# Two-layer conditioned transformer with convolution, mLSTM, latent attention and MLP

A Trainium2 kernel in Tile, and a series of changes to it. Each change is traced through the code, then its result is given.

The kernel runs `DEPTH` = 2 layers over ten token tiles of 128 rows, eight of the sequence and two of the context. `ada_steps` turns the conditioning vector into shifts and scales in `self.mod` and gate rows in the DRAM tile `self.gd`, and at layer 0 the steps of its rounds 1 and 2 are interleaved with `p1_mlstm` by `tick`. `out_proj` gates and normalizes each token tile and stores a residual row tile `xr` in `xr_d`; `next_stream` transposes the normalized rows into the next matmul operand, with those transposes paced behind other matmuls through `self.held`. `mlp` walks 16 blocks of hidden units over the token groups, sums into `acc` tiles, multiplies by `g2` and adds `xr` at block `NB - 2`. Tile orders all engines by tracked accesses and by the slots of each tag, and `after` adds order-only edges.

## The inputs

The reference program's inputs, by name, type and shape:

~~~text
x: float32 [1, 1024, 1024]
c: float32 [1, 1024]
ctx: float32 [1, 256, 1024]
c_ctx: float32 [1024]
w_ada: float32 [2, 1024, 6144]
b_ada: float32 [2, 6144]
w_in: float32 [2, 1024, 1968]
g_qn: float32 [2, 256]
w_uq: float32 [2, 256, 768]
g_kvn: float32 [2, 128]
w_ukv: float32 [2, 128, 1024]
conv_w: float32 [2, 31, 256]
conv_b: float32 [2, 256]
conv_ln_g: float32 [2, 256]
conv_ln_b: float32 [2, 256]
b_gates: float32 [2, 16]
ml_norm_g: float32 [2, 256]
w_out: float32 [2, 1024, 1024]
ln1_g: float32 [2, 1024]
ln1_b: float32 [2, 1024]
w_mlp1: float32 [2, 1024, 4096]
b_mlp1: float32 [2, 4096]
w_mlp2: float32 [2, 4096, 1024]
b_mlp2: float32 [2, 1024]
ln2_g: float32 [2, 1024]
ln2_b: float32 [2, 1024]
~~~

## The kernel

This version passes the check below. Parts that the changes do not touch are left out, as marked.

~~~python
import numpy as np
import concourse.bass as bass
import concourse.tile as tile
from concourse import mybir
from concourse.masks import make_identity
F32 = mybir.dt.float32
F32R = mybir.dt.float32r
BF16 = mybir.dt.bfloat16
I32 = mybir.dt.int32
AF = mybir.ActivationFunctionType
ALU = mybir.AluOpType
AX = mybir.AxisListType
PSUM = bass.MemoryType.PSUM
DRAM = bass.MemoryType.DRAM
P = 128
D = 1024
SEQ = 1024
CTX = 256
NTOK = SEQ + CTX
NT = NTOK // P
NLT = SEQ // P
DEPTH = 2
DFF = 4096
KT = D // P
HEADS = 8
ALPHA = float((2 * DEPTH) ** 0.25)
LN_EPS = 1e-5
RMS_EPS = 1e-6
GROUPS = ((0, 512), (512, 512), (1024, 256))
COL_CONV, COL_MQ, COL_MK, COL_MV, COL_MO, COL_CQ = 0, 512, 768, 1024, 1296, 1552
FM_GQ, FM_GKV, FM_CW, FM_CB, FM_CLG, FM_CLB, FM_MLG = 0, 2, 3, 65, 67, 69, 71
FM_L1G, FM_L1B, FM_L2G, FM_L2B, FM_B1 = 73, 81, 89, 97, 105
FM_N = 137
ZL = 15 + SEQ + 15 + CTX + 15
CTX_OFF = SEQ + 15
class Kern:
    def __init__(self, tc, a, out, dbg=None, depth=DEPTH, stop=None):
        self.tc, self.nc, self.a, self.out = tc, tc.nc, a, out
        self.dbg = dbg or {}
        self.stop = stop
        self.depth = depth
        self.held = []
    def dump(self, name, ap):
        if name in self.dbg:
            self.nc.sync.dma_start(self.dbg[name], ap)
    def pool(self, name, bufs=1, side="left", space=None):
        kw = {"space": space} if space is not None else {"side": side}
        return self.tc.alloc_tile_pool(name=name, bufs=bufs, **kw)
    def after(self, ins, prev):
        self.tc.add_manual_dep(ins.ins, prev.ins.name, mybir.DependencyInfo(
            mybir.DependencyClass.NoSync, mybir.DependencyReason.DATA), reason="pace")
        return ins
    def release_held(self, prev, n=1):
        for _ in range(min(n, len(self.held))):
            for ins in self.held.pop(0):
                self.after(ins, prev)
    def mm3(self, ps, lh, ll, rh, rl, first, last):
        mm = self.nc.tensor.matmul
        mm(ps, lh, rh, start=first, stop=False)
        mm(ps, lh, rl, start=False, stop=False)
        return mm(ps, ll, rh, start=False, stop=last)
    def copy(self, eng, out, in_):
        nc = self.nc
        if eng == "act":
            return nc.scalar.copy(out, in_)
        if eng == "pool":
            return nc.gpsimd.tensor_scalar(out, in_, 1.0, 0.0, ALU.mult, ALU.add)
        return nc.vector.tensor_copy(out, in_)
    def split(self, hi, lo, src, eng="act", lo_eng="dve"):
        h = self.copy(eng, hi, src)
        e = self.nc.gpsimd if lo_eng == "pool" else self.nc.vector
        return h, e.tensor_tensor(lo, src, hi.bitcast(F32), ALU.subtract)
    def rsqrt(self, pool, out, x, scale, eps, n):
        nc = self.nc
        p = out.shape[0]
        v = pool.tile([P, n], F32, name="rs_v", tag="rs_v")[:p]
        t = pool.tile([P, n], F32, name="rs_t", tag="rs_t")[:p]
        nc.vector.tensor_scalar(v, x, scale, eps, ALU.mult, ALU.add)
        nc.vector.tensor_scalar(out.bitcast(I32), v.bitcast(I32), -0.5, float(0x5F3759DF), ALU.mult, ALU.add)
        for _ in range(3):
            nc.vector.tensor_tensor(t, out, out, ALU.mult)
            nc.vector.scalar_tensor_tensor(t, t, -0.5, v, ALU.mult, ALU.mult)
            ins = nc.vector.scalar_tensor_tensor(out, t, 1.5, out, ALU.add, ALU.mult)
        return ins
    def setup(self):
        nc, tc, a = self.nc, self.tc, self.a
        self.cp = self.pool("const")
        cp = self.cp
        self.ident = cp.tile([P, P], F32, name="ident")
        make_identity(nc, self.ident)
        self.dr = self.tc.alloc_tile_pool(name="dram", bufs=1, space=DRAM)
        self.sil = cp.tile([P, KT, 32], F32, name="sil")
        nc.gpsimd.memset(self.sil, 0.0)
        cs = cp.tile([P, KT, 2], F32, name="cs")
        th = self.sil[:, :, 0:2]
        nc.sync.dma_start(cs, a["csT"])
        nc.scalar.activation(th, cs, AF.Tanh, scale=0.5)
        nc.vector.tensor_scalar(cs, cs, 0.5, None, ALU.mult)
        nc.vector.scalar_tensor_tensor(self.sil[:, :, 0:2], th, 1.0, cs, ALU.add, ALU.mult)
        self.fm = {}
        self.mod = {}
        self.gd = {}
        for l in range(self.depth):
            f = cp.tile([P, FM_N], F32, name=f"fm{l}")
            nc.sync.dma_start(f, a["fm"][l])
            nc.vector.tensor_scalar(f[:, FM_CW:FM_CW + 62], f[:, FM_CW:FM_CW + 62], 0.5, None, ALU.mult)
            nc.vector.tensor_scalar(f[:, FM_CLG:FM_CLG + 4], f[:, FM_CLG:FM_CLG + 4], 0.5, None, ALU.mult)
            self.fm[l] = f
            self.mod[l] = {n: cp.tile([P, KT, 2], F32, name=f"{n}_{l}") for n in ("sh1", "sc1", "sh2", "sc2")}
            self.gd[l] = self.dr.tile([2, 2, D], F32, name=f"gd{l}")
    def ada_steps(self, l, rounds, raw_pool, ps, sm_pool, bufs, sm_tag="ada_bs"):
        nc, a = self.nc, self.a
        items = [(r, k, hf) for r in rounds for k in range(KT) for hf in range(2)]
        raw, acc = {}, {}
        def load(i):
            if i < len(items):
                r, k, hf = items[i]
                raw[i] = raw_pool.tile([P, 1024], F32, name="wada", tag="wada", bufs=bufs)
                nc.sync.dma_start(raw[i], a["w_ada"][l, r, k, :, hf * 1024:(hf + 1) * 1024])
        def step(i):
            if i == 0:
                for j in range(bufs):
                    load(j)
            r, k, hf = items[i]
            if k == 0 and hf == 0:
                acc[r] = ps.tile([P, 512], F32, name=f"ada{l}{r}", tag="aux")
            w = raw.pop(i)
            for jj in range(2):
                j = hf * 2 + jj
                nc.tensor.matmul(acc[r][32 * j:32 * j + 32], self.sil[:, k], w[:, jj * 512:(jj + 1) * 512],
                                 start=(k == 0), stop=(k == KT - 1))
            load(i + bufs)
            if k == KT - 1 and hf == 1:
                fin(r)
        def fin(r):
            bs = sm_pool.tile([P, 2, 512], F32, name="ada_bs", tag=sm_tag, bufs=1)
            b, s = bs[:, 0], bs[:, 1]
            for j in range(4):
                nc.sync.dma_start(b[32 * j:32 * j + 32], a["b_ada"][l, r, j][None, :].to_broadcast([32, 512]))
            nc.vector.tensor_tensor(s, acc[r], b, ALU.add)
            names = (("sh1", "sh1", "sc1", "sc1"), (0, 0, "sh2", "sh2"), ("sc2", "sc2", 1, 1))[r]
            pt = ps.tile([P, 4, P], F32, name=f"adat{l}{r}", tag="aux")
            for i in range(4):
                nc.tensor.transpose(pt[:, i], s[:, i * P:(i + 1) * P], self.ident)
            for j in range(4):
                n = names[j]
                if isinstance(n, str):
                    half = j % 2
                    dst = self.mod[l][n][:, half * 4:half * 4 + 4]
                    nc.vector.tensor_scalar(dst, pt[:, :, 32 * j:32 * j + 2], 1.0 if n[:2] == "sc" else 0.0, None, ALU.add)
                else:
                    nc.sync.dma_start(self.gd[l][n, :, (j % 2) * 512:(j % 2) * 512 + 512], s[32 * j:32 * j + 2])
        return [lambda i=i: step(i) for i in range(len(items))]
    def alloc_x(self, pool):
        return [pool.tile([P, NT, KT, P], F32R, name=f"x_{s}", tag=f"x{s[0]}") for s in ("hi", "lo")]
    def x_grp(self, x, gi, s, k):
        t0, n = GROUPS[gi]
        return x[s][:, t0 // P:(t0 + n) // P, k]
    def put_u(self, x, gi, k, src, sc, sh, tmp):
        n = GROUPS[gi][1]
        f = tmp.tile([P, 512], F32, name="u_f", tag="u_f", bufs=2)[:, :n]
        self.nc.vector.tensor_scalar(f, src, sc, sh, ALU.mult, ALU.add)
        self.split(self.x_grp(x, gi, 0, k), self.x_grp(x, gi, 1, k), f.rearrange("p (t c) -> p t c", c=P),
                   "act", "pool" if k % 3 == 0 else "dve")
    def make_u0(self, u, tmp):
        nc, a = self.nc, self.a
        m = self.mod[0]
        for gi, (t0, n) in enumerate(GROUPS):
            r = 0 if gi < 2 else 1
            for kk in range(0, KT, 4):
                x = tmp.tile([P, 4, 512], F32, name="xraw", tag="xraw", bufs=2)[:, :, :n]
                nc.sync.dma_start(x, a["xT"][:, kk:kk + 4, t0:t0 + n])
                for k in range(kk, kk + 4):
                    self.put_u(u, gi, k, x[:, k - kk], m["sc1"][:, k, r:r + 1], m["sh1"][:, k, r:r + 1], tmp)
    def load_w(self, pool, src, c0, n, tag="w"):
        nc = self.nc
        res = []
        for kk in range(0, KT, 4):
            raw = pool.tile([P, 4, 272], F32, name="w_raw", tag=tag + "raw", bufs=2)[:, :, :n]
            nc.sync.dma_start(raw, src[:, kk:kk + 4, c0:c0 + n])
            hi = pool.tile([P, 4, 272], F32R, name="w_hi", tag=tag + "hl", bufs=4)[:, :, :n]
            lo = pool.tile([P, 4, 272], F32R, name="w_lo", tag=tag + "hl", bufs=4)[:, :, :n]
# ... lines 183 to 185 left out
    def proj_fm(self, ps, w, c, u, gi, release=0):
        n = GROUPS[gi][1]
        for k in range(KT):
            wh, wl = w[k // 4]
            ins = self.mm3(ps[:, :n], wh[:, k % 4, c:c + P], wl[:, k % 4, c:c + P],
                           self.x_grp(u, gi, 0, k), self.x_grp(u, gi, 1, k), k == 0, k == KT - 1)
            self.release_held(ins, release)
    def proj_tm(self, ps, w, c, n, u, t):
        for k in range(KT):
            wh, wl = w[k // 4]
            self.mm3(ps[:, :n], u[0][:, t, k], u[1][:, t, k],
                     wh[:, k % 4, c:c + n], wl[:, k % 4, c:c + n], k == 0, k == KT - 1)
    def p1_mlstm(self, l, u, last, ps, wp, hk, ml, steps):
        nc, a = self.nc, self.a
        src = a["w_in"][l]
        steps = list(steps)
        def tick(n=1):
            for _ in range(n):
                if steps:
                    steps.pop(0)()
        self.mqT = ml.tile([P, 2, NTOK], F32, name="mqT")
        w = self.load_w(wp, src, COL_MQ, 256)
        for gi in range(2 if last else 3):
            for j in range(2):
                t0, n = GROUPS[gi]
                pq = ps.tile([P, 512], F32, name="mq_ps", tag="pj")
                self.proj_fm(pq, w, P * j, u, gi, int(gi == 1 and j == 0))
                nc.scalar.copy(self.mqT[:, j, t0:t0 + n], pq[:, :n])
        self.mk = hk.tile([P, NT, 256], F32, name="mk")
        w = self.load_w(wp, src, COL_MK, 256)
        for t in range(NT):
            pk = ps.tile([P, 512], F32, name="mk_ps", tag="pj")
            self.proj_tm(pk, w, 0, 256, u, t)
            nc.scalar.activation(self.mk[:, t], pk[:, :256], AF.Copy, scale=0.125)
            tick(2)
        self.v1 = ml.tile([P, NT, 4, 65], F32, name="v1")
        nc.gpsimd.memset(self.v1[:, :, :, 64:65], 1.0)
        self.xli = ml.tile([P, P], F32, name="xli")
        self.xz = ml.tile([P, P], F32, name="xz")
        nc.gpsimd.memset(self.xli, 0.0)
        nc.gpsimd.memset(self.xz, 0.0)
        bg = ml.tile([P, 16], F32, name="bg")
        nc.sync.dma_start(bg, a["b_gates"][l][None, :].to_broadcast([P, 16]))
        bgv = bg.rearrange("p (d i h) -> p d i h", d=2, i=2)
        w = self.load_w(wp, src, COL_MV, 272)
        for t in range(NT):
            pv = ps.tile([P, 512], F32, name="mv_ps", tag="pj")
            self.proj_tm(pv, w, 0, 272, u, t)
            pg = pv[:, 256:272].rearrange("p (d i h) -> p d i h", d=2, i=2)
            for i, x in enumerate((self.xli, self.xz)):
                nc.vector.tensor_tensor(x.rearrange("p (d c) -> p d c", d=2)[:, :, t * 4:t * 4 + 4], pg[:, :, i], bgv[:, :, i], ALU.add)
            nc.scalar.copy(self.v1[:, t, :, 0:64], pv[:, :256].rearrange("p (h d) -> p h d", h=4))
            tick(2)
        tick(len(steps))
    def residual_steps(self, l, pool):
        nc = self.nc
        st = {}
        def step(t):
            if t == 0:
                for n, i in (("g", 2), ("b", 3)):
                    st[n] = self.bcast(pool, self.a["rows"][l - 1, i], "ln2" + n, "ln2" + n)
                    nc.gpsimd.tensor_scalar(st[n], st[n], ALPHA, 0.0, ALU.mult, ALU.add)
            xt = pool.tile([P, D], F32, name="x_aff", tag="x_aff", bufs=2)
            nc.sync.dma_start(xt, self.x_d[t * P:(t + 1) * P])
            nc.gpsimd.tensor_tensor(xt, xt, st["g"], ALU.mult)
            nc.gpsimd.tensor_tensor(xt, xt, st["b"], ALU.add)
            nc.sync.dma_start(self.x_d[t * P:(t + 1) * P], xt)
        return [lambda t=t: step(t) for t in range(NLT)]
    def p1_conv(self, l, u, last, ps, wp, tmp):
        nc = self.nc
        zt = self.zt
        for p0, n in ((0, 15), (15 + SEQ, 15), (30 + SEQ + CTX, 15)):
            nc.gpsimd.memset(zt[:, :, p0:p0 + n], 0.0)
        for j in range(2):
            w = self.load_w(wp, self.a["w_in"][l], COL_CONV + 256 * j, 256)
            for gi in range(2 if last else 3):
                n = GROUPS[gi][1]
                pa = ps.tile([P, 512], F32, name="conv_a", tag="pj")
                self.proj_fm(pa, w, 0, u, gi)
                pg = ps.tile([P, 512], F32, name="conv_g", tag="pj")
                self.proj_fm(pg, w, P, u, gi)
                th = tmp.tile([P, 512], F32, name="glu_th", tag="glu_th")[:, :n]
                nc.scalar.activation(th, pg[:, :n], AF.Tanh, scale=0.5)
                o = 15 + GROUPS[gi][0] + (15 if gi == 2 else 0)
                nc.vector.scalar_tensor_tensor(zt[:, j, o:o + n], th, 1.0, pa[:, :n], ALU.add, ALU.mult)
    def p1_mla(self, l, u, last, ps, wp, raw):
        nc = self.nc
        nto = NLT if last else NT
        self.cq = raw.tile([P, NT, 416], F32, name="cq")
        self.ssq = raw.tile([P, NT, 2], F32, name="ssq")
        nc.gpsimd.memset(self.ssq, 1.0)
        for c0, n, q, ts in ((0, 256, 256, nto), (256, 160, 128, NT)):
            w = self.load_w(wp, self.a["w_in"][l], COL_CQ + c0, n)
            for t in range(ts):
                pc = ps.tile([P, 512], F32, name="cq_ps", tag="pj")
                self.proj_tm(pc, w, 0, n, u, t)
                nc.scalar.copy(self.cq[:, t, c0:c0 + n], pc[:, :n])
                jk = raw.tile([P, 256], F32, name="sq_junk", tag="sq_junk", bufs=2)
                nc.scalar.activation(jk[:, :q], pc[:, :q], AF.Square, accum_out=self.ssq[:, t, c0 // 256:c0 // 256 + 1])
    def conv_steps(self, l, last, ps, acc, tp, pool):
# ... lines 286 to 291 left out
        def tap(t, dve, pool_):
            for j in range(2):
# ... lines 294 to 300 left out
                else:
                    for c0 in range(0, nz, 656):
                        c = slice(c0, min(nz, c0 + 656))
                        m = tp.tile([P, 656], F32, name="tap", tag="tap")[:, :c.stop - c0]
# ... lines 305 to 310 left out
        st = pool.tile([P, NT, 6], F32, name="c_st")
        mv = pool.tile([P, NT, 2], F32, name="c_mv")
        rs = pool.tile([P, NT], F32, name="c_rs")
        off = lambda t: t * P + (15 if t >= NLT else 0)
        def fwd(t0):
            pt = ps.tile([P, 2, 2, P], F32, name="ct_ps", tag="aux")
# ... lines 317 to 324 left out
        def norm():
            self.rsqrt(pool, rs[:, :nt], mv[:, :nt, 1], 1.0, LN_EPS, nt)
            for t in range(nt):
                nc.vector.tensor_scalar(ct[:, t], ct[:, t], mv[:, t, 0:1], rs[:, t:t + 1], ALU.subtract, ALU.mult)
        def back(t0, j):
            pt = ps.tile([P, 256], F32, name="cb_ps", tag="aux")
            for i in range(2):
                nc.tensor.transpose(pt[:, i * P:(i + 1) * P], ct[:, t0 + i, j * P:(j + 1) * P], self.ident)
            v = pool.tile([P, 2, 256], F32, name="c_v", tag="c_v")
            nc.scalar.activation(v[:, 0], pt, AF.Identity, scale=f[:, FM_CLG + j:FM_CLG + j + 1], bias=f[:, FM_CLB + j:FM_CLB + j + 1])
            nc.scalar.activation(v[:, 1], v[:, 0], AF.Tanh)
            nc.vector.scalar_tensor_tensor(v[:, 0], v[:, 1], 1.0, v[:, 0], ALU.add, ALU.mult)
            self.spill(pool, 4 + j, t0, v[:, 0])
        wait = lambda: None
        post += [wait] * 3
        for t0 in range(0, nt, 2):
# ... lines 341 to 347 left out
    def spill(self, pool, c, t0, src):
        nc = self.nc
        hl = pool.tile([P, 2, 256], F32R, name="sp", tag="sp")
        self.split(hl[:, 0], hl[:, 1], src, "pool", "pool")
        for s in range(2):
            nc.sync.dma_start(self.cat_d[s][:, t0:t0 + 2, c], hl[:, s].bitcast(F32).rearrange("p (t c) -> p t c", c=P))
    def mlstm_gates(self, ps, gp, sm):
        nc = self.nc
        t1 = sm.tile([P, P], F32, name="g_t1")
        nc.scalar.activation(t1, self.xz, AF.Abs)
        nc.scalar.activation(t1, t1, AF.Tanh, scale=0.5)
        half = sm.tile([P, 1], F32, name="g_half")
# ... lines 360 to 362 left out
        pr = ps.tile([P, 2, P], F32, name="g_pr", tag="aux")
        nc.tensor.transpose(pr[:, 0], self.xli, self.ident)
        nc.tensor.transpose(pr[:, 1], self.xz, self.ident)
        g = sm.tile([P, 2, P], F32, name="g_rows")
        nc.vector.tensor_copy(g, pr)
        zero = sm.tile([P, P], F32, name="g_zero")
        nc.gpsimd.memset(zero, 0.0)
        b = sm.tile([P, P], F32, name="g_b")
        cm = sm.tile([P, P], F32, name="g_cm")
        ar = sm.tile([P, P], F32, name="g_a")
# ... lines 373 to 379 left out
        ab = sm.tile([P, 2], F32, name="g_ab")
# ... lines 381 to 383 left out
        pa = ps.tile([P, 2, P], F32, name="g_pa", tag="aux")
        for q in range(2):
            nc.tensor.matmul(pa[0:1, q], ab[:, q:q + 1], self.ident, start=True, stop=True)
        row = sm.tile([1, 2, P], F32, name="g_row")
        nc.vector.tensor_copy(row, pa[0:1])
        mo = sm.tile([1, P], F32, name="g_mo")
        ms = sm.tile([1, P], F32, name="g_ms")
# ... lines 391 to 401 left out
        pm = ps.tile([P, 2, P], F32, name="g_pm", tag="aux")
        nc.tensor.matmul(pm[:, 0, 0:1], ms, self.ident[0:1, 0:1], start=True, stop=True)
        mc = sm.tile([P, 4], F32, name="g_mc")
# ... lines 405 to 409 left out
        md = self.dr.tile([P, P], F32, name="md", tag="md")
        nc.sync.dma_start(md, cm)
        self.md = md
        q = sm.tile([P, 3, P], F32, name="g_q")
# ... lines 414 to 417 left out
        pq = ps.tile([P, 4, P], F32, name="g_pq", tag="aux")
        for i, x in enumerate((ar, q[:, 0], q[:, 1], q[:, 2])):
            nc.tensor.transpose(pq[:, i], x, self.ident)
        y = gp.tile([P, 4, P], F32, name="g_y")
# ... lines 422 to 424 left out
        pd = ps.tile([P, 2, P], F32, name="g_pd", tag="aux")
        nc.tensor.matmul(pd[0:1, 0], mc[:, 3:4], self.ident, start=True, stop=True)
        dr = sm.tile([1, P], F32, name="g_dr")
        nc.vector.tensor_copy(dr, pd[0:1, 0])
        sel = sm.tile([1, 2, P], F32, name="g_sel")
# ... lines 430 to 433 left out
        pb = ps.tile([P, 64], F32, name="g_pb", tag="aux")
        for e in range(2):
            nc.tensor.matmul(pb, sel[:, e], drv[:, e], start=(e == 0), stop=(e == 1))
        self.dec = gp.tile([P, 64], F32, name="g_dec")
        nc.vector.tensor_copy(self.dec, pb)
    def mlstm(self, l, last, ps, ml, wk):
        nc = self.nc
        nto = NLT if last else NT
        C = wk.tile([P, NT, 2, 2, 65], F32, name="C")
# ... lines 443 to 445 left out
        for t in (8, 9, 0, 7, 1, 6, 2, 5, 3, 4):
            pu = ps.tile([P, 2, 2, 65], F32, name="u_ps", tag="aux")
            wv = wk.tile([P, 4, 2, 65], F32, name="wv", tag="wv", bufs=2)
# ... lines 449 to 463 left out
        H = self.mk.rearrange("p t (h d) -> p t h d", h=4)
        kts = []
        for j in range(2):
            kT = wk.tile([P, NTOK], F32, name="kT", tag="kT", bufs=2)
            for t0 in range(0, nto, 4):
                n = min(4, nto - t0)
                pt = ps.tile([P, 4, P], F32, name="kt_ps", tag="aux")
# ... lines 471 to 475 left out
        for h in range(4):
            e, j = h % 2, h // 2
            rows = slice(64 * e, 64 * e + 64)
            ST = wk.tile([P, NT, P], F32, name="ST", tag="ST")
            for t0 in range(0, nto, 4):
                n = min(4, nto - t0)
                pt = ps.tile([P, 4, P], F32, name="st_ps", tag="aux")
# ... lines 483 to 487 left out
            for d in range(2):
                W = wk.tile([P, NT, P], F32, name="W", tag="W", bufs=2)[:, :nto]
# ... lines 490 to 496 left out
            num = wk.tile([P, NT, 2, 65], F32, name="num", tag="num")
            for t in range(nto):
                po = ps.tile([P, 2, 2, 65], F32, name="o_ps", tag="mm")
# ... lines 500 to 507 left out
            dn = wk.tile([P, NT, 2], F32, name="dn", tag="dn")[:, :nto]
# ... lines 509 to 514 left out
    def mlstm_out(self, l, u, last, pm, ps, wp, A1, wk):
# ... lines 516 to 518 left out
        H = self.mk
        w = self.load_w(wp, self.a["w_in"][l], COL_MO, 256)
        def finish(t0, hold=False):
            for j in range(2):
                if hold:
                    self.held.append([])
                pt = ps.tile([P, 256], F32, name="ho_ps", tag="mm" if hold else "aux")
# ... lines 526 to 529 left out
                v = A1.tile([P, 256], F32, name="h_v", tag="h_v")
                nc.scalar.activation(v, pt, AF.Copy, scale=f[:, FM_MLG + j:FM_MLG + j + 1])
                self.spill(A1, 6 + j, t0, v)
        for t0 in range(0, nto, 2):
            for t in (t0, t0 + 1):
                po = pm.tile([P, 512], F32, name="mo_ps", tag="pj")
                self.proj_tm(po, w, 0, 256, u, t)
                th = wk.tile([P, 256], F32, name="th_o", tag="th_o", bufs=1)
# ... lines 538 to 540 left out
            mu = wk.tile([P, 3, 8], F32, name="h_mu", tag="h_mu", bufs=2)
# ... lines 542 to 544 left out
            sq = wk.tile([P, 512], F32, name="h_sq", tag="kT", bufs=2)
# ... lines 546 to 552 left out
    def mla_prep(self, l, last, ps, A, tmp):
# ... lines 554 to 556 left out
        rs = tmp.tile([P, 2, NT], F32, name="mla_rs")
# ... lines 558 to 560 left out
        self.krT = A.tile([P, NTOK], F32, name="krT")
        self.ckn = [A.tile([P, NTOK], F32R, name=f"ckn{s}") for s in range(2)]
        self.cqn = [A.tile([P, 2, NTOK], F32R, name=f"cqn{s}") for s in range(2)]
# ... lines 564 to 568 left out
        cosk = tmp.tile([P, NLT, 32], F32, name="cosk")
        sink = tmp.tile([P, NLT, 32], F32, name="sink")
        nc.sync.dma_start(cosk, a["cosk"])
        nc.sync.dma_start(sink, a["sink"])
        rot = tmp.tile([P, NLT, 32], F32, name="k_rot")
# ... lines 574 to 578 left out
        kr4 = tmp.tile([P, NT, 4, 32], F32, name="kr4")
        nc.vector.tensor_copy(kr4, kr[:, :, None, :].to_broadcast([P, NT, 4, 32]))
        for gi, (t0, n) in enumerate(GROUPS):
            pk = ps.tile([P, 512], F32, name="kr_ps", tag="aux")
# ... lines 583 to 585 left out
            for j in range(3):
                if j < 2 and last and gi == 2:
                    continue
                pt = ps.tile([P, 512], F32, name="cqT_ps", tag="aux")
# ... lines 590 to 597 left out
    def mla_values(self, l, ps, wq, A):
        nc, a = self.nc, self.a
        wr = wq.tile([P, 512], F32, name="wv_raw", tag="raw", bufs=1)
        nc.sync.dma_start(wr, a["w_v"][l])
        wv = [wq.tile([P, 640], F32R, name=f"wvs{s}", tag="wqs", bufs=4)[:, :512] for s in range(2)]
        self.split(wv[0], wv[1], wr)
        self.V = A.tile([P, NT, 512], F32, name="V")
        def value(t):
            c = slice(t * P, (t + 1) * P)
            pv = ps.tile([P, 512], F32, name="v_ps", tag="aux")
            ins = self.mm3(pv, self.ckn[0][:, c], self.ckn[1][:, c], wv[0], wv[1], True, True)
            self.copy("act" if t % 2 else "dve", self.V[:, t], pv)
            return ins
        return value
    def load_qk(self, l, p, raw, tiles):
        self.nc.sync.dma_start(raw, self.a["w_qk"][l, p])
        self.split(*tiles, raw)
        return tiles
    def attention(self, l, last, psc, ps, X, wq, A1, A, B, wqk0, taps, post):
        nc, a = self.nc, self.a
        sc = psc.tile([P, 2560], F32, name="sc")
        ebuf = X.tile([P, 4, NT, 256], F32, name="et", tag="xh")
        kq = X.tile([P, NT * D], F32R, name="kq", tag="xl")
        eb = [ebuf[:, i] for i in range(4)]
        self.ropeT = A.tile([P, NTOK], F32, name="ropeT")
# ... lines 623 to 625 left out
        Es = [B.tile([P, 1280], F32, name="E1"), B.tile([P, 1280], F32, name="E2"), self.krT]
        def rope(i):
            r = slice(64, 128)
            h, lo = self.split(kb[i][0][r], kb[i][1][r], self.krT[r], "act" if i else "pool")
# ... lines 630 to 632 left out
        def load(p):
            wr = wq.tile([P, 640], F32, name="wqk_raw", tag="raw", bufs=1)
            t = [wq.tile([P, 640], F32R, name="wqk_s", tag="wqs", bufs=4) for _ in range(2)]
            wqk[p] = self.load_qk(l, p, wr, t)
        def kproj(p, gi):
            wh, wl = wqk[p]
            t0, n = GROUPS[gi]
            pk = ps.tile([P, 512], F32, name="k_ps", tag="aux")[:, :n]
# ... lines 641 to 648 left out
        def qproj(G, e):
# ... lines 650 to 652 left out
            pq = ps.tile([P, 256], F32, name="q_ps", tag="aux")
# ... lines 654 to 656 left out
            qf = A.tile([P, 256], F32, name="qf", tag="qf")
# ... lines 658 to 661 left out
        def pvmm(G, i):
# ... lines 663 to 666 left out
            if i == 0:
                pvs[G] = ps.tile([P, 2, 256], F32, name="pv", tag="pv")
# ... lines 669 to 673 left out
        def norm(G):
            p, g = groups[G]
            pr = pvs[G][:, 1]
            for q in range(2):
                nc.tensor.transpose(pr[:, q * P:(q + 1) * P], rbs[G][:, q].rearrange("p e d -> p (e d)"), self.ident)
            rsb = B.tile([P, 256], F32, name="rsb", tag="rsb", bufs=1)
            nc.scalar.copy(rsb, pr)
            nc.vector.tensor_tensor(rsb, pvs[G][:, 0], rsb, ALU.mult)
            self.spill(A1, p, 2 * g, rsb)
# ... lines 683 to 704 left out
        def softmax(i, s):
            G, e, q = units[i]
            if (G, e) not in ets:
                ets[G, e] = eb[(2 * G + e) % 4]
                if e == 0:
                    rbs[G] = B.tile([P, 2, 2, 64], F32, name="rb", tag="rb", bufs=3)
            w = s.shape[1]
            Ei = Es[i % 3][:, :w]
            for qq, c in ((q, slice(0, w)),) if q is not None else ((0, slice(0, 256)), (1, slice(256, 512))):
                nm = B.tile([P, 2], F32, name="nm", tag="nm", bufs=6)
                E = Ei[:, c]
# ... lines 716 to 721 left out
        def transpose_parts(i, E, kts):
# ... lines 723 to 725 left out
            if q is None:
                def both():
                    pt = ps.tile([P, 2, 2, P], F32, name="et_ps", tag="aux")
                    for j in range(2):
                        for x in range(2):
                            nc.tensor.transpose(pt[:, j, x], E[:, (2 * x + j) * P:(2 * x + j + 1) * P], self.ident)
                    self.copy("act", et[:, 8:10], pt.rearrange("p j x c -> p j (x c)"))
                return [both]
            while i0 < nk:
# ... lines 735 to 737 left out
                def part(i0=i0, m=m):
                    pt = ps.tile([P, 4, P], F32, name="et_ps", tag="aux")[:, :m]
                    for j in range(m):
                        nc.tensor.transpose(pt[:, j], E[:, (i0 + j) * P:(i0 + j + 1) * P], self.ident)
                    self.copy("act", et[:, kts[i0]:kts[i0] + m, q * P:(q + 1) * P], pt)
# ... lines 743 to 747 left out
        def at(i, *acts):
            plan.setdefault(i, []).extend(acts)
        def values(G, j0, j1, fin):
            for j in range(j0, j1):
                pvmm(G, j)
            if fin:
                norm(G)
# ... lines 755 to 817 left out
    def bcast(self, pool, src, name, tag, bufs=1):
        t = pool.tile([P, D], F32, name=name, tag=tag, bufs=bufs)
        self.nc.sync.dma_start(t, src[None, :].to_broadcast([P, D]))
        return t
    def row_stats(self, pool, r, sm, tagp, junk):
        nc = self.nc
        st = pool.tile([P, 4], F32, name="n_st", tag=tagp + "st", bufs=3)
        if sm is None:
            bn = pool.tile([P, 14], F32, name="n_bn", tag=tagp + "bn", bufs=2)
            for i in range(2):
                nc.vector.bn_stats(bn[:, 6 * i:6 * i + 6], r[:, i * 512:(i + 1) * 512])
            nc.vector.bn_aggr(bn[:, 12:14], bn[:, 0:12])
            self.rsqrt(pool, st[:, 1:2], bn[:, 13:14], 1.0, LN_EPS, 1)
            nc.vector.scalar_tensor_tensor(st[:, 2:3], bn[:, 12:13], -1.0, st[:, 1:2], ALU.mult, ALU.mult)
            return st
        jk = pool.tile([P, D], BF16, name="n_junk", tag=junk, bufs=2)
        nc.vector.tensor_scalar(st[:, 0:1], sm, -1.0 / D, None, ALU.mult)
        nc.scalar.activation(jk, r, AF.Square, bias=st[:, 0:1], accum_out=st[:, 3:4])
        self.rsqrt(pool, st[:, 1:2], st[:, 3:4], 1.0 / D, LN_EPS, 1)
        nc.vector.tensor_tensor(st[:, 2:3], st[:, 0:1], st[:, 1:2], ALU.mult)
        return st
    def norm_rows(self, pool, r, sm, tagp, junk):
        st = self.row_stats(pool, r, sm, tagp, junk)
        self.nc.scalar.activation(r, r, AF.Identity, scale=st[:, 1:2], bias=st[:, 2:3])
    def next_stream(self, ps, x, t0, nt, rows, sc, sh, tmp, tag, hold=False):
        nc = self.nc
        for k in range(KT):
            if hold:
                self.held.append([])
            pt = ps.tile([P, 4, P], F32, name="ns_ps", tag="aux")[:, :nt]
            for i in range(nt):
                ins = nc.tensor.transpose(pt[:, i], rows[i][:, k * P:(k + 1) * P], self.ident)
                if hold:
                    self.held[-1].append(ins)
            f = tmp.tile([P, 4, P], F32, name="ns_f", tag=tag, bufs=2)[:, :nt]
            nc.scalar.activation(f, pt, AF.Identity, scale=sc[:, k], bias=sh[:, k])
            self.split(x[0][:, t0:t0 + nt, k], x[1][:, t0:t0 + nt, k], f, "act", "pool")
    def affine_cols(self, l, g0, b0, sc, sh, name):
        nc = self.nc
        f = self.fm[l]
        s = self.cp.tile([P, KT, 2], F32, name=name + "_s")
        h = self.cp.tile([P, KT, 2], F32, name=name + "_h")
        nc.vector.tensor_tensor(s, sc, f[:, g0:g0 + 8][:, :, None].to_broadcast([P, KT, 2]), ALU.mult)
        nc.vector.tensor_tensor(h, sc, f[:, b0:b0 + 8][:, :, None].to_broadcast([P, KT, 2]), ALU.mult)
        nc.vector.tensor_tensor(h, h, sh, ALU.add)
        return s, h
    def out_proj(self, l, last, p1, pw, ps, x, W1, W2, R, R2):
        nc, a = self.nc, self.a
        nto = NLT if last else NT
        def cat(t0, n=2):
            for s in (1, 0):
                nc.sync.dma_start(x[s][:, t0:t0 + n].bitcast(F32), self.cat_d[s][:, t0:t0 + n])
        wo = []
        for k in range(KT):
            W = W1 if k < 3 else W2
            raw = W1.tile([P, D], F32, name="wo_raw", tag="raw") if k < 3 else R2.tile([P, D], F32, name="wo_raw", tag="r", bufs=6)
            nc.sync.dma_start(raw, a["w_out"][l, :, k])
            wo.append([W.tile([P, D], F32R, name=f"wo{k}{s}") for s in range(2)])
            self.split(*wo[k], raw, "act", "pool" if k % 2 else "dve")
# ... lines 877 to 882 left out
        sc2, sh2 = self.affine_cols(l, FM_L1G, FM_L1B, self.mod[l]["sc2"], self.mod[l]["sh2"], f"u2_{l}")
        rows_a = a["rows"]
        ga = self.bcast(R, rows_a[l, 0], "ln1g", "ga")
        nc.vector.tensor_scalar(ga, ga, ALPHA, None, ALU.mult)
        g1 = bb = None
        rows = {}
        def stream(gi):
            r_ = 0 if gi < 2 else 1
            self.next_stream(ps, x, GROUPS[gi][0] // P, len(rows[gi]), rows[gi], sc2[:, :, r_:r_ + 1], sh2[:, :, r_:r_ + 1], R2, "ns_f", True)
        for ts in ([0, 1, 2], [3], [4], [5, 6, 7]) if last else ([0, 1, 2], [3], [4], [5], [6], [7, 8, 9]):
            if ts[0] == 4:
# ... lines 894 to 897 left out
            for t in ts:
                for hf in range(2):
                    if len(ts) == 3 and t == ts[0]:
                        py[t, hf] = p1.tile([P, 512], F32, name="y_ps", tag="h")
                    else:
                        py[t, hf] = pw.tile([P, 512], F32, name="y_ps", tag="y")
            for t, k in order:
                for hf in range(2):
                    c = slice(hf * 512, hf * 512 + 512)
                    ins = self.mm3(py[t, hf], x[0][:, t, k], x[1][:, t, k], wo[k][0][:, c], wo[k][1][:, c], k == 0, k == KT - 1)
                    if ts[0] >= 5:
                        self.release_held(ins, hf)
            for t in ts:
                gi = t // 4
                r_ = 0 if gi < 2 else 1
                if t in (0, 8):
                    g1 = self.bcast(R, self.gd[l][0, r_], "g1", "g1")
                    bb = self.bcast(R, rows_a[l, 4], "b2", "bb")
                    t1 = self.bcast(R, self.gd[l][1, r_], "g2t", "xr")
                    nc.vector.tensor_tensor(bb, bb, t1, ALU.mult)
                    t1 = self.bcast(R, rows_a[l, 1], "l1b", "xr")
                    nc.vector.scalar_tensor_tensor(bb, t1, ALPHA, bb, ALU.mult, ALU.add)
                if t == 8:
                    stream(1)
                xt = R.tile([P, D], F32, name="x_res", tag="x_res", bufs=2)
                if l == 0:
                    nc.sync.dma_start(xt, a["xtok"][t * P:(t + 1) * P])
                else:
                    nc.sync.dma_start(xt, self.x_d[t * P:(t + 1) * P])
                r = R2.tile([P, D], F32, name="r", tag="r", bufs=6)
                for hf in range(2):
                    c = slice(hf * 512, hf * 512 + 512)
                    nc.vector.tensor_tensor(r[:, c], py[t, hf], g1[:, c], ALU.mult)
                sm = R.tile([P, 1], F32, name="o_sum", tag="o_sum", bufs=2)
                nc.vector.scalar_tensor_tensor(r, xt, ALPHA if l == 0 else 1.0, r, ALU.mult, ALU.add, accum_out=sm)
                self.norm_rows(R, r, sm, "o", "o_junk")
                xr = R.tile([P, D], F32, name="xr", tag="xr")
                nc.vector.tensor_tensor(xr, r, ga, ALU.mult)
                nc.gpsimd.tensor_tensor(xr, xr, bb, ALU.add)
                nc.sync.dma_start(self.xr_d[t * P:(t + 1) * P], xr)
                rows.setdefault(gi, []).append(r)
        stream(1 if last else 2)
    def mlp(self, l, last, p1, p2, ps, x, accp, Ww, Wt, Wh, steps):
        nc, a = self.nc, self.a
        f = self.fm[l]
        NB = 16
        acc = [accp[t // 4].tile([P, D], F32, name=f"acc{t}") for t in range(NLT if last else NT)]
        steps = list(steps)
        ng = 2 if last else 3
        order = [(b, gi) for b in range(NB) for gi in range(ng)]
        g2 = lg = lb = None
        state = {"n": 0}
        def wtile(shp, name):
            i = state["n"] % 10
            state["n"] += 1
            return Ww[i // 5].tile(shp, F32R, name=name, tag="w", bufs=5)
        def first(it):
            nonlocal g2, lg, lb
            b, gi = order[it]
            fin = b == NB - 1
            n = GROUPS[gi][1]
            if (b, gi) == (NB - 2, 0):
                g2 = self.bcast(Wt, self.gd[l][1, 0], "g2", "g2")
            if gi == 0 or (fin and gi == 2):
                ws = [[None, None], [None, None]] if gi == 0 else [[w[0], None] for w in state["w"]]
                for m, i in ((0, 0), (0, 1), (1, 0), (1, 1))[gi:]:
                    ft = 2 * b + i
                    srcw, shp = ((a["w_mlp1"][l, ft], [P, KT, P]), (a["w_mlp2"][l, ft], [P, D]))[m]
                    raw = Ww[0].tile(shp, F32, name=f"w{m}_raw", tag="raw", bufs=2)
                    nc.sync.dma_start(raw, srcw)
                    if m and fin:
                        nc.gpsimd.tensor_tensor(raw, raw, g2, ALU.mult)
# ... lines 970 to 973 left out
            ws = state["w"]
            if b == NB - 1 and gi == 0:
                if last:
                    lg = self.bcast(Wt, a["rows"][l, 2], "ln2g", "lg")
                    lb = self.bcast(Wt, a["rows"][l, 3], "ln2b", "lb")
                else:
                    state["aff"] = self.affine_cols(l, FM_L2G, FM_L2B, self.mod[l + 1]["sc1"], self.mod[l + 1]["sh1"], f"u1_{l + 1}")
            hs = []
            for i in range(2):
                ft = 2 * b + i
                w1h, w1l = ws[i][0]
                ph = p1.tile([P, 512], F32, name="h_ps", tag="h")[:, :n]
                for k in range(KT):
                    ins = self.mm3(ph, w1h[:, k], w1l[:, k], self.x_grp(x, gi, 0, k), self.x_grp(x, gi, 1, k), k == 0, k == KT - 1)
                    if i == 0 and it > 0:
                        self.release_held(ins)
                tm = Wh.tile([P, 512], F32, name="h_tmp", tag="tmp", bufs=2)[:, :n]
                b1 = f[:, FM_B1 + ft:FM_B1 + ft + 1]
                nc.scalar.activation(tm, ph, AF.Relu, bias=b1)
                nc.vector.scalar_tensor_tensor(tm, ph, b1, tm, ALU.add, ALU.mult)
                hl = Wh.tile([P, 2, 512], F32R, name="h_hl", tag="hl", bufs=4)[:, :, :n]
                self.split(hl[:, 0], hl[:, 1], tm, "act")
                hs.append(hl)
            return hs, [w[1] for w in ws]
        def second(it, hs, w2):
            nonlocal g2
            b, gi = order[it]
            if (b, gi) == (NB - 2, 2):
                g2 = self.bcast(Wt, self.gd[l][1, 1], "g2", "g2")
            fin = b == NB - 1
            t0, n = GROUPS[gi]
            r_ = 0 if gi < 2 else 1
            rows, sums = [], {}
            def norm(t):
                r = acc[t]
                if last and t >= NLT - 2:
                    st = self.row_stats(Wt, r, sums[t], "m", "ns")
                    nc.vector.scalar_tensor_tensor(r, r, st[:, 0:1], lg, ALU.add, ALU.mult)
                    for hf in range(2):
                        cc = slice(hf * 512, hf * 512 + 512)
# ... lines 1014 to 1017 left out
                if last:
                    (nc.vector if t % 2 else nc.gpsimd).tensor_tensor(r, r, lg, ALU.mult)
                    nc.gpsimd.tensor_tensor(r, r, lb, ALU.add)
                    nc.sync.dma_start(self.out[t * P:(t + 1) * P], r)
                else:
                    nc.sync.dma_start(self.x_d[t * P:(t + 1) * P], r)
                    rows.append(r)
            tiles = range(t0 // P, (t0 + n) // P)
            for t in tiles:
                po = p2.tile([P, D], F32, name="o_ps", tag="o")
                c = slice(t * P - t0, t * P - t0 + P)
                for hf in range(2):
                    cc = slice(hf * 512, hf * 512 + 512)
                    for i in range(2):
                        ins = self.mm3(po[:, cc], hs[i][:, 0, c], hs[i][:, 1, c], w2[i][0][:, cc], w2[i][1][:, cc], i == 0, i == 1)
                if it == 0:
                    self.release_held(ins, 2)
                r = acc[t]
                if b == 0:
                    nc.vector.tensor_copy(r, po)
                    continue
                if fin and last:
                    sums[t] = Wt.tile([P, 1], F32, name="m_sum", tag="m_sum", bufs=3)
                    nc.vector.scalar_tensor_tensor(r, po, 1.0, r, ALU.mult, ALU.add, accum_out=sums[t])
                else:
                    nc.vector.tensor_tensor(r, po, r, ALU.add)
                if b == NB - 2:
                    xr = Wt.tile([P, D], F32, name="xr2", tag="xr", bufs=1)
                    nc.sync.dma_start(xr, self.xr_d[t * P:(t + 1) * P])
                    nc.gpsimd.tensor_tensor(r, r, g2, ALU.mult)
                    nc.vector.tensor_tensor(r, r, xr, ALU.add)
                if fin and t > tiles[0]:
                    norm(t - 1)
            if fin:
                norm(tiles[-1])
            if it == len(order) - 1:
                self.release_held(ins, KT)
            if rows:
                sc1, sh1 = state["aff"]
                self.next_stream(ps, x, t0 // P, len(rows), rows, sc1[:, :, r_:r_ + 1], sh1[:, :, r_:r_ + 1], Wt, "ns", True)
# ... lines 1058 to 1066 left out
    def run(self):
# ... lines 1068 to 1070 left out
        self.xr_d = self.dr.tile([NTOK, D], F32, name="xr_d")
        self.x_d = self.dr.tile([NTOK, D], F32, name="x_d")
        self.cat_d = [self.dr.tile([P, NT, KT, P], F32, name=f"cat_d{s}") for s in range(2)]
        aux = self.pool("aux", bufs=2, space=PSUM)
        X = self.pool("X", side=L)
        x = self.alloc_x(X)
        for l in range(self.depth):
# ... lines 1078 to 1081 left out
            hk = self.pool(f"hk{l}", side=L)
            tmp = self.pool(f"t1{l}", side=L)
            cz = self.pool(f"cz{l}", side=Rt)
            self.zt = cz.tile([P, 2, ZL], F32, name="zt")
            ml = self.pool(f"ml{l}", side=Rt)
            ap = self.pool(f"ap{l}", side=L)
            if l > 0:
                steps = self.residual_steps(l, ap)
            else:
                sa = self.pool("start", side=L)
                for s in self.ada_steps(0, (0,), ap, aux, ap, 4):
                    s()
                self.make_u0(x, sa)
                sa.release()
                steps = self.ada_steps(0, (1, 2), ap, aux, ap, 4)
            self.p1_mlstm(l, x, last, two, wp, hk, ml, steps)
            ap.release()
            gp = self.pool(f"gp{l}", side=Rt)
            sm = self.pool(f"ms{l}", side=Rt)
            self.mlstm_gates(two, gp, sm)
            sm.release()
            wk = self.pool(f"wk{l}", side=Rt)
            self.mlstm(l, last, two, ml, wk)
# ... lines 1105 to 1114 left out
            wqr = wp.tile([P, 4, 272], F32, name="wqk0_raw", tag="wraw", bufs=2).rearrange("p a b -> p (a b)")[:, :640]
            wqk0 = self.load_qk(l, 0, wqr, [A1.tile([P, 640], F32R, name=f"wqk0{s}") for s in range(2)])
# ... lines 1117 to 1126 left out
            acc = cv.tile([P, 2, CTX_OFF + CTX], F32, name="conv_acc")
            A2 = self.pool(f"A2{l}", side=Rt)
            B = self.pool(f"B{l}", side=Rt)
# ... lines 1130 to 1142 left out
            R = self.pool(f"R{l}", side=Rt)
# ... lines 1144 to 1173 left out
class _Tags:
    def __init__(self, aux, **pools):
        self.aux, self.pools = aux, pools
    def tile(self, shape, dt, name, tag):
        return self.pools.get(tag, self.aux).tile(shape, dt, name=name, tag=tag)
_IN_COLS = np.concatenate([
# ... lines 1180 to 1193 left out
def layout(inp):
    L = DEPTH
# ... lines 1196 to 1225 left out
    T = np.zeros((P, NTOK), np.float32)
# ... lines 1227 to 1234 left out
def kernel(**inputs):
# ... lines 1236 to 1239 left out
    for name, v in layout(inputs).items():
        arrays[f"in_{name}"] = v
        aps[name] = nc.dram_tensor(f"in_{name}", v.shape, mybir.dt.from_np(v.dtype), kind="ExternalInput").ap()
    out = nc.dram_tensor("out", (SEQ, D), F32, kind="ExternalOutput").ap()
# ... lines 1244 to 1248 left out
~~~

## The check

Each version is built for the chip and then run in the instruction-level simulator with its race detector on. The run must end, and the outputs must be finite and agree with the reference within bounds. A version can fail by a data race (a PSUM bank conflict among them), a semaphore race, a deadlock, NaN or inf, wrong values, a read of memory that it has not written, or a refusal by the build. The simulator fills memory that was never written with NaN and refuses most reads of bytes that still belong to an earlier tile. Tile gives a tile its slot at its first write; tiles of one tag take their slots in the order in which the code first writes them, while other ready work may be reordered; a deadlock over slots is found when the kernel is built.

## Change 1, to the kernel above

~~~diff
--- before.py
+++ after.py
@@ -838,7 +838,7 @@
         return st
     def norm_rows(self, pool, r, sm, tagp, junk):
         st = self.row_stats(pool, r, sm, tagp, junk)
-        self.nc.scalar.activation(r, r, AF.Identity, scale=st[:, 1:2], bias=st[:, 2:3])
+        return self.nc.scalar.activation(r, r, AF.Identity, scale=st[:, 1:2], bias=st[:, 2:3])
     def next_stream(self, ps, x, t0, nt, rows, sc, sh, tmp, tag, hold=False):
         nc = self.nc
         for k in range(KT):
@@ -884,8 +884,10 @@
         rows_a = a["rows"]
         ga = self.bcast(R, rows_a[l, 0], "ln1g", "ga")
         nc.vector.tensor_scalar(ga, ga, ALPHA, None, ALU.mult)
-        g1 = bb = None
-        rows = {}
+        bb = self.bcast(R, rows_a[l, 1], "ln1b", "bb")
+        nc.vector.tensor_scalar(bb, bb, ALPHA, None, ALU.mult)
+        g1 = None
+        rows, late = {}, []
         def stream(gi):
             r_ = 0 if gi < 2 else 1
             self.next_stream(ps, x, GROUPS[gi][0] // P, len(rows[gi]), rows[gi], sc2[:, :, r_:r_ + 1], sh2[:, :, r_:r_ + 1], R2, "ns_f", True)
@@ -911,15 +913,10 @@
                 gi = t // 4
                 r_ = 0 if gi < 2 else 1
                 if t in (0, 8):
-                    g1 = self.bcast(R, self.gd[l][0, r_], "g1", "g1")
-                    bb = self.bcast(R, rows_a[l, 4], "b2", "bb")
-                    t1 = self.bcast(R, self.gd[l][1, r_], "g2t", "xr")
-                    nc.vector.tensor_tensor(bb, bb, t1, ALU.mult)
-                    t1 = self.bcast(R, rows_a[l, 1], "l1b", "xr")
-                    nc.vector.scalar_tensor_tensor(bb, t1, ALPHA, bb, ALU.mult, ALU.add)
+                    g1 = self.bcast(R, self.gd[l][0, r_], "g1", "x_res" if t else "g1", 2 if t else 1)
                 if t == 8:
                     stream(1)
-                xt = R.tile([P, D], F32, name="x_res", tag="x_res", bufs=2)
+                xt = R.tile([P, D], F32, name="x_res", tag="x_res" if t < 9 else "g1", bufs=2 if t < 9 else 1)
                 if l == 0:
                     nc.sync.dma_start(xt, a["xtok"][t * P:(t + 1) * P])
                 else:
@@ -937,6 +934,7 @@
                 nc.sync.dma_start(self.xr_d[t * P:(t + 1) * P], xr)
                 rows.setdefault(gi, []).append(r)
         stream(1 if last else 2)
+        self.late = late[-1:]
     def mlp(self, l, last, p1, p2, ps, x, accp, Ww, Wt, Wh, steps):
         nc, a = self.nc, self.a
         f = self.fm[l]
@@ -945,6 +943,7 @@
         steps = list(steps)
         ng = 2 if last else 3
         order = [(b, gi) for b in range(NB) for gi in range(ng)]
+        b2 = self.bcast(Wt, a["rows"][l, 4], "b2", "xr")
         g2 = lg = lb = None
         state = {"n": 0}
         def wtile(shp, name):
~~~

The change makes `bb` a single broadcast of the scaled `ln1b` row, moves the second `g1` and the last `xt` to each other's tags, loads `b2` in `mlp`, and sets `self.late`. Two things are to be checked: whether every `x_res` and `g1` slot is free before its next tile's first write, and whether the `b2` row times `g2` reaches each token's residual sum exactly once.

Tag `x_res` has two slots and `g1` one. At layer 0 the `x_res` tiles are `xt` for t = 0 to 7, the second `g1`, then `xt` for t = 8; `xt` for t = 9 is the second tile of tag `g1`. The second `g1` needs the slot of t = 6's `xt`, last read by that token's `scalar_tensor_tensor`, and t = 8 needs t = 7's. The first `g1` is last read by t = 7's multiplies. None of these reads waits for a later tile, and at layer 1 `nto` is 8, so neither switch is reached. The slots are free.

The removed lines put `rows_a[l, 4]` times `self.gd[l][1, r_]` into `bb`, which reached `acc` through `xr` at `b == NB - 2`. Now `bb` is only `ALPHA` times `rows_a[l, 1]`. In `mlp` the name `b2` is new, and no added line reads it: at `b == 0`, `nc.vector.tensor_copy(r, po)` stores the matmul sum alone, later blocks add theirs, and the `g2` multiply scales only these sums. The term arrives zero times, for every token in both layers, so `out` is normalized from a wrong sum.

Verdict: it gives wrong values.

Result: the version gave wrong values.

~~~text
output 0 (1, 1024, 1024): relative error 1.628e-01 (under 2e-2 is asked for); farthest at (0, 764, 67): -0.7954131364822388 for 2.772289276123047
~~~

## Change 2, to the kernel above

This one passes the check and is taken as given; some later changes start from it.

~~~diff
--- before.py
+++ after.py
@@ -99,7 +99,7 @@
         nc.vector.scalar_tensor_tensor(self.sil[:, :, 0:2], th, 1.0, cs, ALU.add, ALU.mult)
         self.fm = {}
         self.mod = {}
-        self.gd = {}
+        self.gd, self.bd = {}, {}
         for l in range(self.depth):
             f = cp.tile([P, FM_N], F32, name=f"fm{l}")
             nc.sync.dma_start(f, a["fm"][l])
@@ -108,6 +108,7 @@
             self.fm[l] = f
             self.mod[l] = {n: cp.tile([P, KT, 2], F32, name=f"{n}_{l}") for n in ("sh1", "sc1", "sh2", "sc2")}
             self.gd[l] = self.dr.tile([2, 2, D], F32, name=f"gd{l}")
+            self.bd[l] = self.dr.tile([2, D], F32, name=f"bd{l}")
     def ada_steps(self, l, rounds, raw_pool, ps, sm_pool, bufs, sm_tag="ada_bs"):
         nc, a = self.nc, self.a
         items = [(r, k, hf) for r in rounds for k in range(KT) for hf in range(2)]
@@ -251,6 +252,16 @@
             nc.gpsimd.tensor_tensor(xt, xt, st["b"], ALU.add)
             nc.sync.dma_start(self.x_d[t * P:(t + 1) * P], xt)
         return [lambda t=t: step(t) for t in range(NLT)]
+    def residual_consts(self, l, pool, tag, bufs):
+        nc = self.nc
+        t, u = (pool.tile([P, D], F32, name="r_const", tag=tag, bufs=bufs)[:2] for _ in range(2))
+        nc.sync.dma_start(t, self.gd[l][1])
+        nc.sync.dma_start(u, self.a["rows"][l, 4][None, :].to_broadcast([2, D]))
+        nc.gpsimd.tensor_tensor(t, t, u, ALU.mult)
+        nc.sync.dma_start(u, self.a["rows"][l, 1][None, :].to_broadcast([2, D]))
+        nc.gpsimd.tensor_scalar(u, u, ALPHA, 0.0, ALU.mult, ALU.add)
+        nc.gpsimd.tensor_tensor(t, t, u, ALU.add)
+        nc.sync.dma_start(self.bd[l], t)
     def p1_conv(self, l, u, last, ps, wp, tmp):
         nc = self.nc
         zt = self.zt
@@ -838,7 +849,7 @@
         return st
     def norm_rows(self, pool, r, sm, tagp, junk):
         st = self.row_stats(pool, r, sm, tagp, junk)
-        self.nc.scalar.activation(r, r, AF.Identity, scale=st[:, 1:2], bias=st[:, 2:3])
+        return self.nc.scalar.activation(r, r, AF.Identity, scale=st[:, 1:2], bias=st[:, 2:3])
     def next_stream(self, ps, x, t0, nt, rows, sc, sh, tmp, tag, hold=False):
         nc = self.nc
         for k in range(KT):
@@ -885,7 +896,7 @@
         ga = self.bcast(R, rows_a[l, 0], "ln1g", "ga")
         nc.vector.tensor_scalar(ga, ga, ALPHA, None, ALU.mult)
         g1 = bb = None
-        rows = {}
+        rows, late = {}, []
         def stream(gi):
             r_ = 0 if gi < 2 else 1
             self.next_stream(ps, x, GROUPS[gi][0] // P, len(rows[gi]), rows[gi], sc2[:, :, r_:r_ + 1], sh2[:, :, r_:r_ + 1], R2, "ns_f", True)
@@ -912,11 +923,7 @@
                 r_ = 0 if gi < 2 else 1
                 if t in (0, 8):
                     g1 = self.bcast(R, self.gd[l][0, r_], "g1", "g1")
-                    bb = self.bcast(R, rows_a[l, 4], "b2", "bb")
-                    t1 = self.bcast(R, self.gd[l][1, r_], "g2t", "xr")
-                    nc.vector.tensor_tensor(bb, bb, t1, ALU.mult)
-                    t1 = self.bcast(R, rows_a[l, 1], "l1b", "xr")
-                    nc.vector.scalar_tensor_tensor(bb, t1, ALPHA, bb, ALU.mult, ALU.add)
+                    bb = self.bcast(R, self.bd[l][r_], "bb", "bb")
                 if t == 8:
                     stream(1)
                 xt = R.tile([P, D], F32, name="x_res", tag="x_res", bufs=2)
@@ -930,13 +937,14 @@
                     nc.vector.tensor_tensor(r[:, c], py[t, hf], g1[:, c], ALU.mult)
                 sm = R.tile([P, 1], F32, name="o_sum", tag="o_sum", bufs=2)
                 nc.vector.scalar_tensor_tensor(r, xt, ALPHA if l == 0 else 1.0, r, ALU.mult, ALU.add, accum_out=sm)
-                self.norm_rows(R, r, sm, "o", "o_junk")
+                late.append(self.norm_rows(R, r, sm, "o", "o_junk"))
                 xr = R.tile([P, D], F32, name="xr", tag="xr")
                 nc.vector.tensor_tensor(xr, r, ga, ALU.mult)
                 nc.gpsimd.tensor_tensor(xr, xr, bb, ALU.add)
                 nc.sync.dma_start(self.xr_d[t * P:(t + 1) * P], xr)
                 rows.setdefault(gi, []).append(r)
         stream(1 if last else 2)
+        self.late = late[-1:]
     def mlp(self, l, last, p1, p2, ps, x, accp, Ww, Wt, Wh, steps):
         nc, a = self.nc, self.a
         f = self.fm[l]
@@ -989,7 +997,10 @@
                         self.release_held(ins)
                 tm = Wh.tile([P, 512], F32, name="h_tmp", tag="tmp", bufs=2)[:, :n]
                 b1 = f[:, FM_B1 + ft:FM_B1 + ft + 1]
-                nc.scalar.activation(tm, ph, AF.Relu, bias=b1)
+                relu = nc.scalar.activation(tm, ph, AF.Relu, bias=b1)
+                if it == 0 and i == 1:
+                    for ins in self.late:
+                        self.after(ins, relu)
                 nc.vector.scalar_tensor_tensor(tm, ph, b1, tm, ALU.add, ALU.mult)
                 hl = Wh.tile([P, 2, 512], F32R, name="h_hl", tag="hl", bufs=4)[:, :, :n]
                 self.split(hl[:, 0], hl[:, 1], tm, "act")
@@ -1086,14 +1097,14 @@
             ml = self.pool(f"ml{l}", side=Rt)
             ap = self.pool(f"ap{l}", side=L)
             if l > 0:
-                steps = self.residual_steps(l, ap)
+                steps = self.residual_steps(l, ap) + [lambda: self.residual_consts(l, ap, "x_aff", 2)]
             else:
                 sa = self.pool("start", side=L)
                 for s in self.ada_steps(0, (0,), ap, aux, ap, 4):
                     s()
                 self.make_u0(x, sa)
                 sa.release()
-                steps = self.ada_steps(0, (1, 2), ap, aux, ap, 4)
+                steps = self.ada_steps(0, (1, 2), ap, aux, ap, 4) + [lambda: self.residual_consts(0, ap, "wada", 4)]
             self.p1_mlstm(l, x, last, two, wp, hk, ml, steps)
             ap.release()
             gp = self.pool(f"gp{l}", side=Rt)
~~~

## Change 3, on top of change 2

~~~diff
--- before.py
+++ after.py
@@ -1097,14 +1097,14 @@
             ml = self.pool(f"ml{l}", side=Rt)
             ap = self.pool(f"ap{l}", side=L)
             if l > 0:
-                steps = self.residual_steps(l, ap) + [lambda: self.residual_consts(l, ap, "x_aff", 2)]
+                steps = self.residual_steps(l, ap)
             else:
                 sa = self.pool("start", side=L)
                 for s in self.ada_steps(0, (0,), ap, aux, ap, 4):
                     s()
                 self.make_u0(x, sa)
                 sa.release()
-                steps = self.ada_steps(0, (1, 2), ap, aux, ap, 4) + [lambda: self.residual_consts(0, ap, "wada", 4)]
+                steps = self.ada_steps(0, (1, 2), ap, aux, ap, 4)
             self.p1_mlstm(l, x, last, two, wp, hk, ml, steps)
             ap.release()
             gp = self.pool(f"gp{l}", side=Rt)
~~~

The change takes the `residual_consts` lambda off both `steps` lists, leaving `residual_steps` and `ada_steps` as the work handed to `p1_mlstm`. Two things are to be checked: whether `self.bd[l]` holds both rows before `out_proj` broadcasts it into `bb`, and whether `tick(len(steps))` still issues every remaining step before `ap.release()`.

`self.bd[l]` is created in `setup` by `self.dr.tile([2, D], F32, name=f"bd{l}")`, which writes nothing. Its one writer is the last line of `residual_consts`, `nc.sync.dma_start(self.bd[l], t)`, and the two lambdas removed here were the only calls of that method. `out_proj` still runs `bb = self.bcast(R, self.bd[l][r_], "bb", "bb")` at t = 0. That DMA has no earlier write to depend on, so it copies a row that was never written.

For the steps, layer 0 leaves 2 rounds × 8 `k` × 2 halves = 32 and layer 1 leaves 8. The two `NT` = 10 loops of `p1_mlstm` call `tick(2)` 20 times, room for 40 pops, so both lists are empty before `tick(len(steps))` and before `ap.release()`. This place holds.

The first place decides. In layer 0 the broadcast reads row 0 of `bd0` for all 128 partitions, 128 × 1024 elements of the simulator's NaN fill. Every one of them would go into `bb`, and from there into `xr` and `xr_d`.

Verdict: it produces NaN or inf.

Result: the version produced NaN or inf.

~~~text
NonfiniteError: bd0_81 has 131072 nan elements, 100%
~~~

## Change 4, on top of change 2

~~~diff
--- before.py
+++ after.py
@@ -997,10 +997,7 @@
                         self.release_held(ins)
                 tm = Wh.tile([P, 512], F32, name="h_tmp", tag="tmp", bufs=2)[:, :n]
                 b1 = f[:, FM_B1 + ft:FM_B1 + ft + 1]
-                relu = nc.scalar.activation(tm, ph, AF.Relu, bias=b1)
-                if it == 0 and i == 1:
-                    for ins in self.late:
-                        self.after(ins, relu)
+                nc.scalar.activation(tm, ph, AF.Relu, bias=b1)
                 nc.vector.scalar_tensor_tensor(tm, ph, b1, tm, ALU.add, ALU.mult)
                 hl = Wh.tile([P, 2, 512], F32R, name="h_hl", tag="hl", bufs=4)[:, :, :n]
                 self.split(hl[:, 0], hl[:, 1], tm, "act")
~~~

The change drops the ordering edge that placed the `norm_rows` activation in `self.late` after the second `Relu` of the first `mlp` iteration. Two things are to be checked: whether tracked data dependencies alone order that activation against every access of its `r` tile, and whether the held `next_stream` transposes and the `h` PSUM slots can always make progress without the edge.

The activation in `self.late` is the in-place `Identity` on the last token's `r`, t = 9 at layer 0 and t = 7 at layer 1. Ahead of it, `scalar_tensor_tensor` writes `r` and `sm`, the `Square` reads `r` into `st[:, 3:4]`, and `rsqrt` and a `tensor_tensor` fill the `st[:, 1:2]` and `st[:, 2:3]` that it reads. After it, `nc.vector.tensor_tensor(xr, r, ga, ALU.mult)` and the transposes of `rows[i]` read `r`. Each is a tracked access of a tile. The `Relu` touches `ph`, `b1` and `tm`, none of them shared with the activation, and the dropped edge was `NoSync`. Data dependencies fix every access of `r`.

The held transposes wait for `r` and for the matmul that `release_held` names; without the edge `r` can only be ready sooner, and the second wait did not involve the edge. Tag `h` also serves `y_ps` of t = 0 in both layers, t = 7 at layer 0 and t = 5 at layer 1, freed by the multiplies with `g1`, which do not wait for that activation. `ph` is freed by the `Relu` and the `scalar_tensor_tensor` after it. No tile changes tag, `bufs` or place in its tag's order, and taking edges from a graph without a cycle creates none. `self.late` is still assigned and is no longer read.

Verdict: it passes the check.

Result: the version passed the check.

## Change 5, to the kernel above

~~~diff
--- before.py
+++ after.py
@@ -838,7 +838,7 @@
         return st
     def norm_rows(self, pool, r, sm, tagp, junk):
         st = self.row_stats(pool, r, sm, tagp, junk)
-        self.nc.scalar.activation(r, r, AF.Identity, scale=st[:, 1:2], bias=st[:, 2:3])
+        return self.nc.scalar.activation(r, r, AF.Identity, scale=st[:, 1:2], bias=st[:, 2:3])
     def next_stream(self, ps, x, t0, nt, rows, sc, sh, tmp, tag, hold=False):
         nc = self.nc
         for k in range(KT):
@@ -884,8 +884,10 @@
         rows_a = a["rows"]
         ga = self.bcast(R, rows_a[l, 0], "ln1g", "ga")
         nc.vector.tensor_scalar(ga, ga, ALPHA, None, ALU.mult)
-        g1 = bb = None
-        rows = {}
+        bb = self.bcast(R, rows_a[l, 1], "ln1b", "bb")
+        nc.vector.tensor_scalar(bb, bb, ALPHA, None, ALU.mult)
+        g1 = None
+        rows, late = {}, []
         def stream(gi):
             r_ = 0 if gi < 2 else 1
             self.next_stream(ps, x, GROUPS[gi][0] // P, len(rows[gi]), rows[gi], sc2[:, :, r_:r_ + 1], sh2[:, :, r_:r_ + 1], R2, "ns_f", True)
@@ -911,15 +913,10 @@
                 gi = t // 4
                 r_ = 0 if gi < 2 else 1
                 if t in (0, 8):
-                    g1 = self.bcast(R, self.gd[l][0, r_], "g1", "g1")
-                    bb = self.bcast(R, rows_a[l, 4], "b2", "bb")
-                    t1 = self.bcast(R, self.gd[l][1, r_], "g2t", "xr")
-                    nc.vector.tensor_tensor(bb, bb, t1, ALU.mult)
-                    t1 = self.bcast(R, rows_a[l, 1], "l1b", "xr")
-                    nc.vector.scalar_tensor_tensor(bb, t1, ALPHA, bb, ALU.mult, ALU.add)
+                    g1 = self.bcast(R, self.gd[l][0, r_], "g1", "x_res" if t else "g1", 2 if t else 1)
                 if t == 8:
                     stream(1)
-                xt = R.tile([P, D], F32, name="x_res", tag="x_res", bufs=2)
+                xt = R.tile([P, D], F32, name="x_res", tag="x_res" if t < 9 else "g1", bufs=2 if t < 9 else 1)
                 if l == 0:
                     nc.sync.dma_start(xt, a["xtok"][t * P:(t + 1) * P])
                 else:
@@ -930,13 +927,14 @@
                     nc.vector.tensor_tensor(r[:, c], py[t, hf], g1[:, c], ALU.mult)
                 sm = R.tile([P, 1], F32, name="o_sum", tag="o_sum", bufs=2)
                 nc.vector.scalar_tensor_tensor(r, xt, ALPHA if l == 0 else 1.0, r, ALU.mult, ALU.add, accum_out=sm)
-                self.norm_rows(R, r, sm, "o", "o_junk")
+                late.append(self.norm_rows(R, r, sm, "o", "o_junk"))
                 xr = R.tile([P, D], F32, name="xr", tag="xr")
                 nc.vector.tensor_tensor(xr, r, ga, ALU.mult)
                 nc.gpsimd.tensor_tensor(xr, xr, bb, ALU.add)
                 nc.sync.dma_start(self.xr_d[t * P:(t + 1) * P], xr)
                 rows.setdefault(gi, []).append(r)
         stream(1 if last else 2)
+        self.late = late[-1:]
     def mlp(self, l, last, p1, p2, ps, x, accp, Ww, Wt, Wh, steps):
         nc, a = self.nc, self.a
         f = self.fm[l]
@@ -945,6 +943,7 @@
         steps = list(steps)
         ng = 2 if last else 3
         order = [(b, gi) for b in range(NB) for gi in range(ng)]
+        b2 = self.bcast(Wt, a["rows"][l, 4], "b2", "xr")
         g2 = lg = lb = None
         state = {"n": 0}
         def wtile(shp, name):
@@ -989,7 +988,10 @@
                         self.release_held(ins)
                 tm = Wh.tile([P, 512], F32, name="h_tmp", tag="tmp", bufs=2)[:, :n]
                 b1 = f[:, FM_B1 + ft:FM_B1 + ft + 1]
-                nc.scalar.activation(tm, ph, AF.Relu, bias=b1)
+                relu = nc.scalar.activation(tm, ph, AF.Relu, bias=b1)
+                if it == 0 and i == 1:
+                    for ins in self.late:
+                        self.after(ins, relu)
                 nc.vector.scalar_tensor_tensor(tm, ph, b1, tm, ALU.add, ALU.mult)
                 hl = Wh.tile([P, 2, 512], F32R, name="h_hl", tag="hl", bufs=4)[:, :, :n]
                 self.split(hl[:, 0], hl[:, 1], tm, "act")
~~~

The change builds `bb` from the scaled `ln1b` row alone, exchanges tags for late `g1` and `xt` tiles, loads `b2` in `mlp`, and orders `self.late` behind an early `Relu`. Two things are to be checked: whether `acc` receives the `b2` row scaled by `g2` exactly once, and whether the `Relu` can complete without waiting for the activation in `self.late`.

At `b == 0`, `nc.vector.tensor_copy(r, po)` fills `acc` with the matmul sum. At `b == NB - 2` the sum is multiplied by `g2` and `xr` is added; in the last block `g2` is already in the `w_mlp2` weights. In the kernel above, the product of `rows_a[l, 4]` and `self.gd[l][1, r_]` entered through `bb` inside `xr`. Here `bb` holds only `ALPHA` times `rows_a[l, 1]`. The new `b2` is loaded into `Wt`, and no added line reads that new name. The product reaches `acc` zero times.

The `Relu` at `it == 0`, `i == 1` reads `b1` and `ph`, whose matmuls read `self.x_grp(x, gi, 0, k)` and `self.x_grp(x, gi, 1, k)` with `gi` = 0, token tiles 0 to 3. The activation in `self.late` rewrites `r` of t = 9 at layer 0 or t = 7 at layer 1. In `first`, `release_held` needs `it > 0`, so it ties no held transpose to these matmuls, and no compute instruction reads `b2`. The edge adds order and closes no circle among these dependencies.

The missing product alters every token's residual sum in both layers, and `out` has wrong values.

Verdict: it gives wrong values.

Result: the version gave wrong values.

~~~text
output 0 (1, 1024, 1024): relative error 1.628e-01 (under 2e-2 is asked for); farthest at (0, 764, 67): -0.7954131364822388 for 2.772249937057495
~~~
